# A change to a kernel

A Trainium2 kernel in Tile. Each change is traced through the code before it is run; then its result is given, and at the end why.

## The inputs

From the reference program:

~~~python
D_MODEL = 1024
BATCH = 1
SEQ = 1024
DEPTH = 1
CHUNK = 64
HEAD_DIM = 64
A_HEADS = 4
A_LEFT_CHUNKS = 8
A_MAX_REL = 128
B_HEADS = 4
C_HEADS = 4
IDX_HEADS = 4
IDX_DIM = 64
TOPK_MAX = 256
N_BRANCH = 3
MIX_W = 256
D_FF = 2816
CONV_W = 3
Q_BLOCK = 128
ROPE_THETA = 10000.0
EPS = 1e-6
NEG = -1e30
COL_SIZES = (MIX_W, MIX_W, MIX_W,
             MIX_W, MIX_W, MIX_W, B_HEADS,
             MIX_W, HEAD_DIM, HEAD_DIM,
             IDX_HEADS * IDX_DIM, IDX_DIM, IDX_HEADS,
             N_BRANCH * D_MODEL)
N_IN = sum(COL_SIZES)
kernel_name = "hybrid_streaming_encoder"
_drawn_inputs = setup_inputs
def setup_inputs(seed: int = 0) -> dict:
    key = jax.random.key(seed)
    ks = jax.random.split(key, 16)
    f32 = jnp.float32
    nrm = lambda k, shape, s: jax.random.normal(k, shape, f32) * s
    return {
        'x': nrm(ks[0], (BATCH, SEQ, D_MODEL), 1.0),
        'c': nrm(ks[1], (BATCH, D_MODEL), 1.0),
        'w_ada': nrm(ks[2], (DEPTH, D_MODEL, 6 * D_MODEL), D_MODEL ** -0.5),
        'b_ada': nrm(ks[3], (DEPTH, 6 * D_MODEL), 0.01),
        'norm_g': 1.0 + nrm(ks[4], (DEPTH, 4, D_MODEL), 0.05),
        'w_in': nrm(ks[5], (DEPTH, D_MODEL, N_IN), D_MODEL ** -0.5),
        'b_gate': nrm(ks[6], (DEPTH, N_BRANCH, D_MODEL), 0.01),
        'rel_table': nrm(ks[7], (DEPTH, A_HEADS, 2 * A_MAX_REL + 1), 0.2),
        'b_forget': jax.random.uniform(ks[8], (DEPTH, B_HEADS), f32, 1.0, 4.0),
        'w_branch': nrm(ks[9], (DEPTH, N_BRANCH, MIX_W, D_MODEL), MIX_W ** -0.5),
        'w_out': nrm(ks[10], (DEPTH, D_MODEL, D_MODEL), D_MODEL ** -0.5),
        'w_up': nrm(ks[11], (DEPTH, D_MODEL, 2 * D_FF), D_MODEL ** -0.5),
        'conv_w': nrm(ks[12], (DEPTH, CONV_W, D_FF), CONV_W ** -0.5),
        'conv_b': nrm(ks[13], (DEPTH, D_FF), 0.01),
        'w_down': nrm(ks[14], (DEPTH, D_FF, D_MODEL), D_FF ** -0.5),
    }
def setup_inputs(seed=0):
    import zlib
    import numpy as np
    out = dict(_drawn_inputs(seed))
    spreads = {}
    factors = {'b_ada': 2.851, 'b_gate': 28.165, 'rel_table': 4.098, 'conv_b': 8.0}
    for name, (base, spread) in spreads.items():
        noise = np.random.default_rng([zlib.crc32(name.encode()), seed]).standard_normal(out[name].shape)
        drawn = base * np.exp(spread * noise) if base else spread * noise
        out[name] = __import__('jax').numpy.asarray(drawn.astype(out[name].dtype))
    for name, factor in factors.items():
        out[name] = (out[name] * factor).astype(out[name].dtype)
    return out
~~~

## The kernel

This version passes the check below. Parts that the changes do not touch are left out, as marked.

~~~python
from contextlib import ExitStack
import concourse.bass as bass
import concourse.tile as tile
from concourse import mybir
from concourse._compat import with_exitstack
F32 = mybir.dt.float32
F32R = mybir.dt.float32r
BF = mybir.dt.bfloat16
I32 = mybir.dt.int32
AF = mybir.ActivationFunctionType
OP = mybir.AluOpType
PSUM = bass.MemoryType.PSUM
DRAM = bass.MemoryType.DRAM
P = 128
S = 1024
D = 1024
KD = D // P
NB = S // P
HALF = 512
DH = 64
NF = 2816 // P
N_IN = 5320
TOPK = 256
EPS = 1e-6
N_RAW, N_E, N_K4, N_B4, N_STK, N_PT, N_BI, N_P4 = 3, 5, 9, 7, 4, 2, 1, 12
AHEAD = 1
N_T2 = 3
PRIO_S = 0
N_LATE = 2
D_AHEAD = 2
D_LOAD = 2
YG_POOL = (2, 2, 2, 2, 2, 2, 2, 1)
D_POOL = (2, 4, 5)
PRIO_N = 60
N_BANKS = {"d": 2, "s": 3, "n": 3}
N_EARLY = 12
RATE_IDX = 0.3
PRIO = 0
FPRIO = 30
PULLS = (1, 0.7, 0.7, 1.25, 1.25, 0, 0)
RATES = (0.45,) * 6
NEG = -1e30
C_QA, C_KA, C_VA = 0, 256, 512
C_QB, C_KB, C_VB, C_FB = 768, 1024, 1280, 1536
C_QC, C_KC, C_VC = 1540, 1796, 1860
C_QI, C_KI, C_WI, C_ZG = 1924, 2180, 2244, 2248
@with_exitstack
def encoder_layer(ctx: ExitStack, tc: tile.TileContext, x, w_ada, w_in, w_branch, w_out, w_up, w_down,
                  vec_a, vec_c, rel_pad, b_forget, cos_t, sin_t, out, dbg=None):
    nc = tc.nc
    act = nc.scalar
    dve = nc.vector
    pool = nc.gpsimd
    pe = nc.tensor
    def dump(name, ap):
        if dbg and name in dbg:
            nc.sync.dma_start(dbg[name], ap)
    const = ctx.enter_context(tc.tile_pool(name="const", bufs=1))
    hp = ctx.enter_context(tc.tile_pool(name="hp", bufs=2))
    rawp = ctx.enter_context(tc.tile_pool(name="rawp", bufs=N_RAW))
    w4p = ctx.enter_context(tc.tile_pool(name="w4p", bufs=4))
    k4p = ctx.enter_context(tc.tile_pool(name="k4p", bufs=N_K4))
    small = ctx.enter_context(tc.tile_pool(name="small", bufs=4))
    psum = ctx.enter_context(tc.tile_pool(name="psum", bufs=2, space=PSUM))
    dram = ctx.enter_context(tc.tile_pool(name="dram", bufs=1, space=DRAM))
    x1_spill = dram.tile([S, D], F32, name="x1_spill")
    y_spill = dram.tile([3, 2, P, S], F32, name="y_spill")
    qc_spill = dram.tile([2, P, S], F32, name="qc_spill")
    M_spill = dram.tile([KD, P, 2, S], F32, name="M_spill")
    u_spill = dram.tile([NF, P, S], F32, name="u_spill")
    gate_spill = dram.tile([N_EARLY, P, S], F32, name="gate_spill")
    hh = hp.tile([P, KD, S], F32R, tag="h", name="hh")
    hl = hp.tile([P, KD, S], F32R, tag="h", name="hl")
    def raw4(name, shape=(P, 1024), dt=F32):
        return rawp.tile(list(shape), dt, tag="raw", name=name, bufs=N_RAW)
    def e4(name, shape=(P, 1024), dt=F32):
        return rawp.tile(list(shape), dt, tag="e", name=name, bufs=N_E)
    def k4(name, dt=F32, shape=(P, 1024)):
        return k4p.tile(list(shape), dt, tag="k4", name=name)
    def w4(name, shape):
        return w4p.tile(list(shape), F32R, tag="w4", name=name)
    def bank(tag, name):
        return psum.tile([P, HALF], F32, tag=tag, name=name, bufs=N_BANKS[tag])
    def sm(name, cols=1, dt=F32):
        return small.tile([P, cols], dt, tag=f"sm{cols}", name=name, bufs=40 if cols == 1 else 6)
    scp = ExitStack()
    sc_pool = scp.enter_context(tc.tile_pool(name="scores", bufs=1))
    bf_b = sc_pool.tile([P, 4], F32, name="bf_b")
    far = sc_pool.tile([P, 4], F32, name="far")
    boot = ExitStack()
    bootp = boot.enter_context(tc.tile_pool(name="boot", bufs=1))
    va = bootp.tile([112, P], F32, name="va")
    nc.sync.dma_start(va, vec_a)
    vc = bootp.tile([88, P], F32, name="vc")
    nc.sync.dma_start(vc, vec_c)
    dist = bootp.tile([P, P], I32, name="dist")
    pool.iota(dist, pattern=[[1, P]], base=0, channel_multiplier=-1)
    summ = bootp.tile([P, P], I32, name="summ")
    pool.iota(summ, pattern=[[1, P]], base=-(P - 1), channel_multiplier=1)
    ident = const.tile([P, P], F32, name="ident")
    dve.tensor_scalar(ident, dist, 0.0, None, op0=OP.is_equal)
    cmask = sc_pool.tile([P, 2 * P], F32, name="cmask")
    flip, upper = cmask[:, 0:P], cmask[:, P:]
    dve.tensor_scalar(flip, summ, 0.0, None, op0=OP.is_equal)
    dve.tensor_scalar(upper, dist, 0.0, None, op0=OP.is_ge)
    ident_r = sc_pool.tile([P, P], F32R, name="ident_r")
    dve.tensor_scalar(ident_r, dist, 0.0, None, op0=OP.is_equal)
    future = sc_pool.tile([P, P], F32R, name="future")
    dve.tensor_scalar(future, dist, 0.0, NEG, op0=OP.is_gt, op1=OP.mult)
    ones = sc_pool.tile([P, P], F32, name="ones")
    dve.memset(ones, 1.0)
    one = const.tile([P, 1], F32, name="one")
    dve.memset(one, 1.0)
    mhalf = const.tile([P, 1], F32, name="mhalf")
    dve.memset(mhalf, -0.5)
    cols = const.tile([P, 112], F32, name="cols")
    ccol = const.tile([P, 88], F32, name="ccol")
    pc = bank("n", "pc")
    pe.transpose(pc[:, 0:112], va, ident[0:112, 0:112])
    pe.transpose(pc[:, 128:216], vc, ident[0:88, 0:88])
    dve.tensor_copy(cols, pc[:, 0:112])
    dve.tensor_copy(ccol, pc[:, 128:216])
    boot.close()
    b_ada = cols[:, 0:48]
    norm_g = cols[:, 48:80]
    c_raw = cols[:, 80:88]
    gate_b = const.tile([P, 24], F32, name="gate_b")
    dve.tensor_scalar(gate_b, cols[:, 88:112], 0.5, None, op0=OP.mult)
    c_act = const.tile([P, KD], F32, name="c_act")
    act.activation(c_act, c_raw, AF.Tanh, scale=0.5)
    dve.scalar_tensor_tensor(c_act, c_act, 1.0, c_raw, op0=OP.add, op1=OP.mult)
    dve.tensor_scalar(c_act, c_act, 0.5, None, op0=OP.mult)
    mod = const.tile([P, 48], F32, name="mod")
    mod_b1 = const.tile([P, 48], F32, name="mod_b1")
# ... lines 135 to 137 left out
    mod_g = const.tile([P, 48], F32, name="mod_g")
# ... lines 139 to 141 left out
    def ada_load(srcs, alloc):
        wv = w_ada.rearrange("(k p) c -> p k c", p=P)
        raw = [alloc(f"ada_raw{g}", (P, 4, 2, P)) for g in range(2)]
        for g in range(2):
            ks_ = slice(4 * g, 4 * g + 4)
            if srcs[1] == srcs[0] + 1:
                nc.sync.dma_start(raw[g].rearrange("p k t c -> p k (t c)"), wv[:, ks_, srcs[0] * P:(srcs[0] + 2) * P])
            else:
                for j, u in enumerate(srcs):
                    nc.sync.dma_start(raw[g][:, :, j, :], wv[:, ks_, u * P:(u + 1) * P])
        return [raw[k // 4][:, k % 4] for k in range(KD)]
    def ada_steps(per_k):
        acc = small.tile([P, 2, 2, P], F32, tag="ada_acc", name="ada_acc", bufs=1)
        for k in range(KD):
            if k < 2:
                dve.tensor_scalar(acc[:, k], per_k[k], c_act[:, k:k + 1], None, op0=OP.mult)
            else:
                dve.scalar_tensor_tensor(acc[:, k % 2], per_k[k], c_act[:, k:k + 1], acc[:, k % 2],
                                         op0=OP.mult, op1=OP.add)
            yield acc
    def ada_end(srcs, acc):
        pm = bank("n", "ada_ps")
        for j, t in enumerate(srcs):
            for h in range(2):
                pe.matmul(pm[:, j:j + 1], acc[:, h, j], one, start=(h == 0), stop=(h == 1))
        for j, t in enumerate(srcs):
            last = dve.scalar_tensor_tensor(mod[:, t:t + 1], pm[:, j:j + 1], mod_b1[:, t:t + 1],
                                            mod_g[:, t:t + 1], op0=OP.add, op1=OP.mult)
        return last
    def ada_piece(srcs, per_k):
        for acc in ada_steps(per_k):
            pass
        ada_end(srcs, acc)
    def rstd_of(ss, name):
        v = sm(name)
        dve.tensor_scalar(v, ss, 1.0 / D, EPS, op0=OP.mult, op1=OP.add)
        r = sm(name + "r")
        pool.tensor_tensor(r, v, mhalf, op=OP.pow)
        return r
    def split(raw_ap, shape, name, eng=None, alloc=None):
        hi = (alloc or w4)(name + "h", shape)
        lo = (alloc or w4)(name + "l", shape)
        act.activation(hi, raw_ap, AF.Copy)
        (eng or dve).tensor_tensor(lo, raw_ap, hi.bitcast(F32), op=OP.subtract)
        return hi, lo
    def load_cols(w, c0, name, alloc=raw4, n=P):
        raw = alloc(name, (P, KD, P))
        nc.sync.dma_start(raw[:, :, 0:n], w[:, c0:c0 + n].rearrange("(k p) c -> p k c", p=P))
        return raw
    def mm_steps(o, wh, wl, hf):
        ts_ = slice(hf * HALF, (hf + 1) * HALF)
        for k in range(KD):
            if k:
                yield
            pe.matmul(o, wh[:, k], hh[:, k, ts_], start=(k == 0), stop=False)
            pe.matmul(o, wh[:, k], hl[:, k, ts_], start=False, stop=False)
            pe.matmul(o, wl[:, k], hh[:, k, ts_], start=False, stop=(k == KD - 1))
    def mm_feat(o, wh, wl, hf):
        for _ in mm_steps(o, wh, wl, hf):
            pass
    scores = {b: sc_pool.tile([P, P * (b + 1)], F32, name=f"sc{b}") for b in range(2, NB)}
    vC = sc_pool.tile([P, NB, DH], F32, name="vC")
    wi = sc_pool.tile([P, NB, 4], F32, name="wi")
    fb = sc_pool.tile([P, NB, 4], F32, name="fb")
    logf = sc_pool.tile([P, NB, 4], F32, name="logf")
    ab = sc_pool.tile([P, NB, 4], F32, name="ab")
    junk = k4("junk", BF, (P, 2048))
    junk_d, junk_a = junk[:, 0:1024], junk[:, 1024:]
    p1 = ExitStack()
    b4p = p1.enter_context(tc.tile_pool(name="b4p", bufs=N_B4))
    def b4(name, shape=(P, 1024), dt=F32):
        return b4p.tile(list(shape), dt, tag="b4", name=name)
    def b4r(name, shape=(P, 1024)):
        return b4(name, shape, F32R)
    k4_any = lambda n, shape: k4(n, F32, shape)
    ada_in = {0: ada_load((0, 8), k4_any)}
    xn = []
    for t in range(NB):
        xt = (e4 if t < N_E else k4 if t < 7 else b4)(f"x{t}")
        nc.sync.dma_start(xt, x[t * P:(t + 1) * P, :])
        xn.append(xt)
    raw_qi = [load_cols(w_in, C_QI + j * P, f"raw_qi{j}", raw4 if j else b4) for j in range(2)]
    ada_in[1] = ada_load((1, 9), raw4)
    raw_kk = b4("raw_kk", (P, KD, P))
    for o, cc, n in ((0, C_KC, 64), (64, C_KI, 64)):
        nc.sync.dma_start(raw_kk[:, :, o:o + n], w_in[:, cc:cc + n].rearrange("(k p) c -> p k c", p=P))
    nc.sync.dma_start(bf_b, bass.AP(tensor=b_forget.tensor, offset=b_forget.offset, ap=[[0, P], [1, 4]]))
    nc.sync.dma_start(far, bass.AP(tensor=rel_pad.tensor, offset=rel_pad.offset + 2 * P,
                                   ap=[[0, P], [rel_pad.shape[1], 4], [1, 1]]))
    for k in range(2, 4):
        ada_in[k] = ada_load((k, 8 + k), k4_any if k % 2 == 0 else raw4)
    g0 = []
    g0_ps = [[bank("d", "g0_0a"), bank("d", "g0_0b")], [bank("s", "g0_1a"), bank("s", "g0_1b")],
             [bank("s", "g0_2a"), bank("n", "g0_2b")]]
    h32 = {}
    def x_norm(t):
        ss = sm(f"ss{t}")
        act.activation(junk_a, xn[t], AF.Square, accum_out=ss)
        r = rstd_of(ss, f"r{t}")
        dve.tensor_scalar(xn[t], xn[t], r, None, op0=OP.mult)
    turned = {}
    def g0_turn(k, hf):
        pt = bank("n", f"xT{k}_{hf}")
        for t in range(4):
            pe.transpose(pt[:, t * P:(t + 1) * P], xn[hf * 4 + t][:, k * P:(k + 1) * P], ident)
        turned[k, hf] = pt
    def g0_hi(k, hf):
        if not hf:
            h32[k] = b4(f"h32_{k}")
        hs = slice(hf * HALF, (hf + 1) * HALF)
        act.activation(h32[k][:, hs], turned[k, hf], AF.Identity, bias=mod[:, k:k + 1], scale=mod[:, 8 + k:9 + k])
        act.activation(hh[:, k, hs], h32[k][:, hs], AF.Copy)
    def g0_lo(k, hf):
        hs = slice(hf * HALF, (hf + 1) * HALF)
        pool.tensor_tensor(hl[:, k, hs], h32[k][:, hs], hh[:, k, hs].bitcast(F32), op=OP.subtract)
    def g0_mm(k, m, lo):
        wh, wl = g0[m]
        for hf in range(2):
            ts_ = slice(hf * HALF, (hf + 1) * HALF)
            o = g0_ps[m][hf]
            if lo:
                pe.matmul(o, wh[:, k], hl[:, k, ts_], start=False, stop=(k == KD - 1))
            else:
                pe.matmul(o, wh[:, k], hh[:, k, ts_], start=(k == 0), stop=False)
                pe.matmul(o, wl[:, k], hh[:, k, ts_], start=False, stop=False)
    def wqi(j):
        g0.append(split(raw_qi[j], (P, KD, P), f"wqi{j}"))
    E = mybir.EngineType
    with tc.manual_schedule(engines={E.Activation, E.DVE, E.Pool, E.PE}):
        for acc in ada_steps(ada_in[0]):
            pass
# ... lines 273 to 285 left out
        for k in range(KD):
# ... lines 287 to 289 left out
            if k + 1 < KD:
# ... lines 291 to 296 left out
                else:
                    for acc in steps:
                        pass
                    g0.append(split(raw_kk, (P, KD, P), "wkk", alloc=lambda n, sh: k4(n, F32R, sh)))
                if k + 4 < KD:
                    ada_in[k + 4] = ada_load((k + 4, 12 + k), k4_any if k % 2 == 0 else raw4)
            else:
                for hf in range(2):
# ... lines 305 to 312 left out
            for m in range(3):
                g0_mm(k, m, True)
    cos = k4("cos")
    sin = k4("sin")
    nc.sync.dma_start(cos, cos_t)
    nc.sync.dma_start(sin, sin_t)
    raw_m = raw4("raw_m", (P, KD, P))
    for o, cc, n in ((0, C_VC, 64), (64, C_WI, 4), (68, C_FB, 4)):
        nc.sync.dma_start(raw_m[:, :, o:o + n], w_in[:, cc:cc + n].rearrange("(k p) c -> p k c", p=P))
    wm2 = split(raw_m[:, :, 0:72], (P, KD, 72), "wm2")
    dump("hh", hh.bitcast(F32))
    def rope(halves, name, scale, alloc):
        z = alloc("z_" + name)
        zs = b4("zs_" + name)
        for hf in range(2):
            act.activation(z[:, hf * HALF:(hf + 1) * HALF], halves[hf], AF.Copy, scale=scale)
        for q in range(4):
            nc.sync.dma_start(zs[q * 32:q * 32 + 32], z[(q ^ 1) * 32:(q ^ 1) * 32 + 32])
        dve.tensor_tensor(z, z, cos, op=OP.mult)
        pool.tensor_tensor(zs, zs, sin, op=OP.mult)
        dve.tensor_tensor(z, z, zs, op=OP.add)
        return z
    def stack_q(alloc, z, off, name, eng=None):
        q = alloc(name)
        own, oth = slice(off, off + 64), slice(64 - off, 128 - off)
        act.activation(q[own], z[own], AF.Copy)
        (eng or dve).tensor_tensor(q[oth], z[own], q[own].bitcast(F32), op=OP.subtract)
        return q
    def stack_k(alloc, z, off, name, eng=None):
        k1 = stack_q(alloc, z, off, name + "1", eng)
        k2 = alloc(name + "2")
        nc.sync.dma_start(k2[0:64].bitcast(F32), k1[64:128].bitcast(F32))
        nc.sync.dma_start(k2[64:128].bitcast(F32), k1[0:64].bitcast(F32))
        return k1, k2
    def qk(o, q, ks, qb, k0, n, masked=False):
        qs = q[:, qb * P:(qb + 1) * P]
        pe.matmul(o[:, 0:n], qs, ks[0][:, k0:k0 + n], start=True, stop=False)
        if masked:
            pe.matmul(o[:, n - P:n], ident_r, future, start=False, stop=False)
        pe.matmul(o[:, 0:n], qs, ks[1][:, k0:k0 + n], start=False, stop=True)
    z_qi = [rope(g0_ps[m], f"qi{m}", 1.0, b4) for m in range(2)]
    z_kk = rope(g0_ps[2], "kk", 1.0, k4)
    dump("z_qi0", z_qi[0])
    dump("z_kk", z_kk)
# ... lines 357 to 371 left out
    def v_weights(c0, name, alloc):
        ws = []
        for g in range(2):
            raw = raw4(f"raw_{name}{g}", (P, 4, 256))
            nc.sync.dma_start(raw, w_in[g * 512:(g + 1) * 512, c0:c0 + 256].rearrange("(k p) c -> p k c", p=P))
            ws.append(split(raw, (P, 4, 256), f"{name}{g}", pool, alloc))
        return ws
    def v_tiles(name):
        return [k4(f"{name}{g}", F32, (P, 4, 256)) for g in range(2)]
    def v_steps(ws, v, t, name):
        o = bank("d", f"{name}ps{t}")
        tk = slice(t * P, (t + 1) * P)
        for k in range(KD):
            if k and k % 2 == 0:
                yield
            hi, lo = ws[k // 4]
            pe.matmul(o[:, 0:256], hh[:, k, tk], hi[:, k % 4], start=(k == 0), stop=False)
            pe.matmul(o[:, 0:256], hh[:, k, tk], lo[:, k % 4], start=False, stop=False)
            pe.matmul(o[:, 0:256], hl[:, k, tk], hi[:, k % 4], start=False, stop=(k == KD - 1))
        act.activation(v[t // 4][:, t % 4], o[:, 0:256], AF.Copy)
        yield
    def m_tile(c0, name, evac):
        def prep():
            return split(load_cols(w_in, c0, "raw_" + name), (P, KD, P), "w" + name, pool)
        def steps(w):
            for hf in range(2):
                o = bank("d", f"{name}_{hf}")
                yield from mm_steps(o, w[0], w[1], hf)
                evac(o, hf)
                yield
        return prep, steps
    def z_tile(c0, name, scale, into, key):
        def evac(o, hf):
            if not hf:
                into[key] = k4("z_" + name)
            act.activation(into[key][:, hf * HALF:(hf + 1) * HALF], o, AF.Copy, scale=scale)
        return m_tile(c0, name, evac)
    def run_all(items, marks):
        w = items[0][0]()
        for n, (_, steps) in enumerate(items):
            w_next = items[n + 1][0]() if n + 1 < len(items) else None
            yield from steps(w)
            w = w_next
            marks.append(n)
    z_A, z_B, vA, vB, qc_parts = {}, {}, [], [], []
    def values(c0, name, into):
        def prep():
            return v_weights(c0, name, w4)
        def steps(ws):
            into.extend(v_tiles(name))
            for t in range(NB):
                yield from v_steps(ws, into, t, name)
        return prep, steps
    def gate(b, m, done):
        tg = []
        def evac(o, hf):
            if not hf:
                tg.append(k4(f"tg{b}_{m}"))
            act.activation(tg[0][:, hf * HALF:(hf + 1) * HALF], o, AF.Tanh, scale=0.5,
                           bias=gate_b[:, b * 8 + m:b * 8 + m + 1])
            if hf:
                done(tg[0])
        return m_tile(C_ZG + b * D + m * P, f"g{b}_{m}", evac)
    early = [i for i in range(3 * KD) if (i + 1) * N_EARLY // (3 * KD) > i * N_EARLY // (3 * KD)]
    def early_gate(i):
        return gate(early[i] // KD, early[i] % KD, lambda tg: nc.sync.dma_start(gate_spill[i], tg))
    def qc_tile(j):
        prep, steps = m_tile(C_QC + j * P, f"qc{j}", lambda o, hf: qc_parts.append(o))
        def with_rope(w):
            yield from steps(w)
            nc.sync.dma_start(qc_spill[j], rope(qc_parts[-2:], f"qc{j}", DH ** -0.5, b4))
        return prep, with_rope
    def z_AB(z, cq, ck, j, n):
        return [z_tile(cq + j * P, f"q{n}{j}", 1.0, z, f"q{j}"),
                z_tile(ck + j * P, f"k{n}{j}", DH ** -0.5, z, f"k{j}")]
# ... lines 447 to 455 left out
    def tick(n_tiles):
        fill["due"] += n_tiles * fill["rate"]
        while fill["due"] >= 1.0:
            fill["due"] -= 1.0
            with tc.high_priority(-FPRIO):
                next(fill["steps"], None)
    def drain(n_items):
        while len(marks) < n_items and next(fill["steps"], 0) != 0:
            pass
    k_idx = stack_k(b4r, z_kk, 64, "ki")
    def idx_q(h):
        return stack_q(b4r, z_qi[h // 2], (h % 2) * 64, f"qi{h}")
    q_next = idx_q(0)
    fill["rate"] = RATE_IDX
    for h in range(4):
        q_idx = q_next
        for b in range(NB - 1, 1, -1):
            n = P * (b + 1)
            w_h = wi[:, b, h:h + 1]
            for c0 in range(0, n, HALF):
# ... lines 476 to 481 left out
                else:
                    rl = e4(f"rl{b}_{h}", (P, HALF))
                    act.activation(rl[:, 0:w], o[:, 0:w], AF.Relu)
                    dve.scalar_tensor_tensor(sc_, rl[:, 0:w], w_h, sc_, op0=OP.mult, op1=OP.add)
# ... lines 486 to 499 left out
    TB = list(range(2, NB))
    on_act = {6, 4, 3}
    lim = sc_pool.tile([P, 6], F32, name="lim")
# ... lines 503 to 505 left out
    cnt = sc_pool.tile([P, 6], F32, name="cnt")
    hit = sc_pool.tile([P, 6], I32, name="hit")
    res = sc_pool.tile([P, 6], I32, name="res")
    thr = sc_pool.tile([P, 6], I32, name="thr")
    def count_below(j, b):
        n = P * (b + 1)
        t_f = thr.bitcast(F32)[:, j:j + 1]
        if b in on_act:
            act.activation(junk_a[:, 0:n], scores[b], AF.Sign, scale=-1.0, bias=t_f, accum_out=cnt[:, j:j + 1])
        else:
            dve.tensor_scalar(junk_d[:, 0:n], scores[b], t_f, None, op0=OP.is_lt, op1=OP.add,
                              accum_out=cnt[:, j:j + 1])
    def select_keys():
        sgn = sc_pool.tile([P, 6], F32, name="sgn")
# ... lines 520 to 535 left out
        below = sc_pool.tile([P, 6], F32, name="below")
        res_f = res.bitcast(F32)
        mag = sc_pool.tile([P, 6], F32, name="mag")
# ... lines 539 to 549 left out
        for j, b in enumerate(TB):
            n = P * (b + 1)
            t_f = res_f[:, j:j + 1]
            gtq = k4(f"gtq{b}", BF, (P, 2048))
            gt = gtq[:, 0:1024]
            eq = gtq[:, 1024:2048]
            cs = k4(f"cs{b}")
            dve.tensor_scalar(gt[:, 0:n], scores[b], t_f, None, op0=OP.is_gt, op1=OP.add, accum_out=below[:, j:j + 1])
            dve.tensor_scalar(eq[:, 0:n], scores[b], t_f, None, op0=OP.is_equal)
# ... lines 559 to 567 left out
    def pull(n=1.0):
        owed[0] += n
        while owed[0] >= 1.0:
            owed[0] -= 1.0
            next(background, None)
# ... lines 573 to 578 left out
    stk = p2.enter_context(tc.tile_pool(name="stk", bufs=N_STK))
    ptp = p2.enter_context(tc.tile_pool(name="ptp", bufs=N_PT))
    vhp = p2.enter_context(tc.tile_pool(name="vhp", bufs=1))
    bip = p2.enter_context(tc.tile_pool(name="bip", bufs=N_BI))
    def stk_t(n):
        return stk.tile([P, 1024], F32R, tag="stk", name=n)
    def bias_t(n):
        return bip.tile([P, 1024], F32, tag="bias", name=n)
# ... lines 587 to 590 left out
    cum = sc_pool.tile([P, NB, 4], F32, name="cum")
    tot = sc_pool.tile([P, NB, 4], F32, name="tot")
# ... lines 593 to 599 left out
    def soft(hd, g):
# ... lines 601 to 603 left out
        for i in blocks:
            j0 = hd["first"](i)
            n = P * (i + 1 - j0)
            e = e4(f"{name}e{i}")
            mx = None
            bias = hd["bias"](i, n)
# ... lines 610 to 631 left out
    def weigh(hd, g, probs):
# ... lines 633 to 635 left out
        for j in range(probs[blocks[0]][1], blocks[1] + 1):
            jobs.append((j, [u for u, i in enumerate(blocks) if probs[i][1] <= j <= i]))
        acc = bank("n", f"{name}y{g}")
        pairs = [jobs[a:a + 2] for a in range(0, len(jobs), 2)]
        pairs.sort(key=lambda pr: not any(len(qs) == 2 for _, qs in pr))
        n_todo = len(jobs)
        n_mm = 0
        for a, pr in enumerate(pairs):
# ... lines 644 to 646 left out
            tick(sum(len(qs) for _, qs in pr))
            for j, qs in sorted(pr, key=lambda r: -len(r[1])):
                c0 = pos
                for u in qs:
                    e, j0 = probs[blocks[u]]
                    pe.transpose(pt[:, pos:pos + P], e[:, (j - j0) * P:(j - j0 + 1) * P], ident)
                    pos += P
                segs.append((j, qs, c0, pos))
            ph = ptp.tile([P, HALF], F32R, tag="ph", name=f"{name}ph{g}_{a}")
            pl = ptp.tile([P, HALF], F32R, tag="pl", name=f"{name}pl{g}_{a}")
# ... lines 657 to 667 left out
    def v_split(pieces, name):
        t = vhp.tile([P, NB, P], F32R, tag="vhl", name=name)
        for ap, b0 in pieces:
            nb = ap.shape[1]
            act.activation(t[:, b0:b0 + nb, 0:64], ap, AF.Copy)
            pool.tensor_tensor(t[:, b0:b0 + nb, 64:128], ap, t[:, b0:b0 + nb, 0:64].bitcast(F32), op=OP.subtract)
        return t
    def head_A(h):
        ba = bias_t(f"ba{h}")
        hk = raw4(f"hk{h}", (P, 2, P))
        rp = rel_pad[h]
        for d in range(2):
# ... lines 680 to 684 left out
        act.activation(ba[:, 3 * P:4 * P], pt[:, P:2 * P], AF.Copy)
        with tc.issue_after(start_end.ins):
            dve.tensor_copy(ba[:, 0:3 * P], far[:, h:h + 1].to_broadcast([P, 3 * P]))
        pool.memset(ba[0:64, 4 * P + 64:5 * P], NEG)
        pool.memset(ba[64:128, 0:64], NEG)
        off = (h % 2) * 64
        return dict(name=f"A{h}", off=off, causal=False, first=lambda i: max(0, i - 4),
                    bias=lambda i, n: ba[:, 5 * P - n:5 * P],
                    q=stack_q(stk_t, z_A[f"q{h // 2}"], off, f"Aq{h}", pool),
                    ks=stack_k(stk_t, z_A[f"k{h // 2}"], off, f"Ak{h}", pool),
                    v=lambda: v_split([(vA[g][:, :, h * 64:h * 64 + 64], g * 4) for g in range(2)], f"Av{h}"))
    def head_B(h):
        nb_ = bias_t(f"nb{h}")
# ... lines 698 to 702 left out
        off = (h % 2) * 64
        return dict(name=f"B{h}", off=off, causal=True, first=lambda i: 0,
                    bias=lambda i, n: nb_[:, 0:n],
                    q=stack_q(stk_t, z_B[f"q{h // 2}"], off, f"Bq{h}", pool),
                    ks=stack_k(stk_t, z_B[f"k{h // 2}"], off, f"Bk{h}", pool),
                    v=lambda: v_split([(vB[g][:, :, h * 64:h * 64 + 64], g * 4) for g in range(2)], f"Bv{h}"))
    C = {}
    def head_C(h):
# ... lines 711 to 714 left out
        if h % 2 == 0:
            C["z"] = k4(f"z_qc{h // 2}")
            nc.sync.dma_start(C["z"], qc_spill[h // 2])
        off = (h % 2) * 64
        def values():
            if h == 0:
                C["v"] = v_split([(vC[:, :, :], 0)], "Cv")
            return C["v"]
        return dict(name=f"C{h}", off=off, causal=False, first=lambda i: 0,
                    bias=lambda i, n: (cmask[:, P:], cmask)[i] if i < 2 else scores[i],
                    q=stack_q(stk_t, C["z"], off, f"Cq{h}", pool), ks=C["ks"], v=values)
    heads = [(f, h) for f in (head_A, head_B, head_C) for h in range(4)]
    needs = {(head_A, 2): n_first + 2, (head_B, 0): need_B0, (head_B, 2): need_B2}
    pending = []
    def finish_one():
        hd, g, probs = pending.pop(0)
        with tc.high_priority(PRIO):
            weigh(hd, g, probs)
        if g == 3 and hd["off"]:
            nc.sync.dma_start(y_spill[hd["yi"][0], hd["yi"][1]], hd["y"])
    nxt = None
    y_cur = None
    for n_h, (f, h) in enumerate(heads):
        hd = nxt or f(h)
        if h % 2 == 0:
            y_cur = k4(f"y{n_h // 2}")
        fill["rate"] = RATES[n_h // 2]
        hd["y"], hd["yi"] = y_cur, (n_h // 4, (h // 2))
        hd["vhl"] = hd["v"]()
        for g in range(4):
            with tc.high_priority(PRIO):
                pending.append((hd, g, soft(hd, g)))
            if g == 3 and n_h + 1 < len(heads):
                drain(needs.get(heads[n_h + 1], 0))
# ... lines 749 to 760 left out
    def late_gate(b, m):
        got = []
        prep, steps = gate(b, m, got.append)
        for _ in steps(prep()):
            pass
        return got[0]
# ... lines 767 to 771 left out
    p4p = p3.enter_context(tc.tile_pool(name="p4p", bufs=N_P4))
    def p4(name, shape=(P, 1024), dt=F32):
        return p4p.tile(list(shape), dt, tag="p4", name=name)
    def p4r(name, shape=(P, 1024)):
        return p4(name, shape, F32R)
    ada_todo = [(a, a + 1) for v in (2, 3, 4) for a in range(v * 8, v * 8 + 8, 2)]
    ada_next = None
    M = [None] * KD
    for b in range(3):
        y_s = []
        for j in range(2):
            yt = k4(f"yb{b}_{j}")
            nc.sync.dma_start(yt, y_spill[b, j])
            y_s.append(split(yt, (P, S), f"y{b}_{j}", alloc=lambda n, sh: e4(n, sh, F32R)))
        for m in range(KD):
            wb = p4r(f"wb{b}_{m}", (P, 2, 2, P))
            rb = raw4(f"wbr{b}_{m}", (P, 2, P))
            nc.sync.dma_start(rb, w_branch[b][:, m * P:(m + 1) * P].rearrange("(k p) c -> p k c", p=P))
            act.activation(wb[:, 0], rb, AF.Copy)
            dve.tensor_tensor(wb[:, 1], rb, wb[:, 0].bitcast(F32), op=OP.subtract)
            if b * KD + m in early:
                tg = k4(f"tgb{b}_{m}")
                nc.sync.dma_start(tg, gate_spill[early.index(b * KD + m)])
            else:
# ... lines 796 to 810 left out
            if b == 2:
                mh = k4(f"Mh{m}", F32R)
                act.activation(mh, M[m], AF.Copy, scale=0.5)
                dve.scalar_tensor_tensor(M[m].bitcast(F32R), M[m], 0.5, mh.bitcast(F32), op0=OP.mult, op1=OP.subtract)
                nc.sync.dma_start(M_spill[m][:, 0], mh.bitcast(F32))
                nc.sync.dma_start(M_spill[m][:, 1], M[m])
            if b or m:
                if ada_next is not None:
                    ada_piece(*ada_next)
                ada_next = None
                if ada_todo:
                    a = ada_todo.pop(0)
                    ada_next = (a, ada_load(a, k4_any))
    p3.close()
    opp = ctx.enter_context(tc.tile_pool(name="opp", bufs=3))
    def t2(name, shape=(P, HALF)):
        return opp.tile(list(shape), F32, tag="t2", name=name, bufs=N_T2)
    def mod_row(v, halves, banks=None):
        for g in range(2):
            o = banks[g] if banks else bank("s", f"row{v}_{g}")
            for k in range(4):
                c = v * 8 + g * 4 + k
                pe.transpose(o[:, k * P:(k + 1) * P], mod[:, c:c + 1].to_broadcast([P, P]), ident)
            act.activation(halves[g], o, AF.Copy)
    def proj_tokens(n_k, operand, w, blocks, banks, name, stagger, engs):
        tags = iter(banks)
        o = [[bank(next(tags), f"{name}o{t}{e}") for e in range(2)] for t in range(len(blocks))]
        ts_ = slice(blocks[0] * P, (blocks[-1] + 1) * P)
        ops = []
        for k in range(n_k):
            raw = raw4(f"{name}raw{k}", (P, D))
            nc.sync.dma_start(raw, w[k * P:(k + 1) * P, :])
            wh, wl = split(raw, (P, D), f"{name}w{k}", engs[k % len(engs)])
            s = operand(k, ts_)
            ops.append((s, wh, wl))
            if k < n_k - stagger:
                steps = [(k, t) for t in range(len(blocks))]
            elif k < n_k - 1:
                continue
            else:
                steps = [(kk, t) for t in range(len(blocks)) for kk in range(n_k - stagger, n_k)]
            for kk, t in steps:
                s_, wh_, wl_ = ops[kk]
                tk = slice(t * P, (t + 1) * P)
                for e in range(2):
                    es = slice(e * HALF, (e + 1) * HALF)
                    pe.matmul(o[t][e], s_[:, 0, tk], wh_[:, es], start=(kk == 0), stop=False)
                    pe.matmul(o[t][e], s_[:, 0, tk], wl_[:, es], start=False, stop=False)
                    pe.matmul(o[t][e], s_[:, 1, tk], wh_[:, es], start=False, stop=(kk == n_k - 1))
        return o
    def normed(o, g_row, x1, tmp, name):
        ss2 = sm(name + "ss2", 2)
        for e in range(2):
            act.activation(tmp[:, e * HALF:(e + 1) * HALF], o[e], AF.Square, accum_out=ss2[:, e:e + 1])
        ss = sm(name + "ss")
        dve.tensor_tensor(ss, ss2[:, 0:1], ss2[:, 1:2], op=OP.add)
        r = rstd_of(ss, name)
        for e in range(2):
            es = slice(e * HALF, (e + 1) * HALF)
            dve.scalar_tensor_tensor(tmp[:, es], o[e], r, g_row[:, es], op0=OP.mult, op1=OP.mult)
        dve.tensor_tensor(x1, x1, tmp, op=OP.add)
    G1 = k4("G1")
    mod_row(2, (G1[:, 0:HALF], G1[:, HALF:]))
    big = [hp.tile([P, 2, 2, 4, 4, P], F32R, tag="h", name=f"big{j}") for j in range(2)]
    left = {"A11": big[0][:, 0], "A12": big[0][:, 1], "A22": big[1][:, 0], "S1": big[1][:, 1]}
    for n in ("S2", "S4", "S3"):
        left[n] = opp.tile([P, 2, 4, 4, P], F32R, tag="left", name=f"left_{n}")
    def put_left(name, src, i, eng):
        t = left[name]
        act.activation(t[:, 0, i], src, AF.Copy)
        eng.tensor_tensor(t[:, 1, i], src, t[:, 0, i].bitcast(F32), op=OP.subtract)
    h_even = [None]
    def second_norm(x1, xn2, tb):
        ss = sm(f"s2_{tb}")
        act.activation(xn2, x1, AF.Square, accum_out=ss)
        r = rstd_of(ss, f"n2_{tb}")
        dve.tensor_scalar(xn2, x1, r, None, op0=OP.mult)
        h32 = k4(f"h2_{tb}", F32, (P, KD, P))
        for g in range(2):
            pt = bank("n", f"xT2_{tb}_{g}")
            for kk in range(4):
                k = g * 4 + kk
                pe.transpose(pt[:, kk * P:(kk + 1) * P], xn2[:, k * P:(k + 1) * P], ident)
            for kk in range(4):
                k = g * 4 + kk
                if kk % 2:
                    act.activation(h32[:, k], pt[:, kk * P:(kk + 1) * P], AF.Identity,
                                   bias=mod[:, 24 + k:25 + k], scale=mod[:, 32 + k:33 + k])
                else:
                    dve.tensor_scalar(h32[:, k], pt[:, kk * P:(kk + 1) * P], mod[:, 32 + k:33 + k],
                                      mod[:, 24 + k:25 + k], op0=OP.mult, op1=OP.add)
        i = tb // 2
        lo, hi = h32[:, 0:4], h32[:, 4:8]
        if tb % 2 == 0:
            h_even[0] = h32
            put_left("A11", lo, i, dve)
            put_left("A12", hi, i, pool)
            return
        even = h_even[0]
        s = {n: t2(f"{n}_{i}", (P, 4, P)) for n in ("S1", "S2", "S3", "S4")}
        dve.tensor_tensor(s["S1"], lo, hi, op=OP.add)
        pool.tensor_tensor(s["S3"], even[:, 0:4], lo, op=OP.subtract)
        put_left("A22", hi, i, pool)
        dve.tensor_tensor(s["S2"], s["S1"], even[:, 0:4], op=OP.subtract)
        put_left("S1", s["S1"], i, dve)
        dve.tensor_tensor(s["S4"], even[:, 4:8], s["S2"], op=OP.subtract)
        put_left("S2", s["S2"], i, dve)
        put_left("S4", s["S4"], i, dve)
        put_left("S3", s["S3"], i, pool)
    w0, w1, w2, cb = (ccol[:, a * NF:(a + 1) * NF] for a in range(4))
    k4_first = lambda n, shape, dt: k4(n, dt, shape)
    w4_first = lambda n, shape, dt: w4(n, shape)
    R0 = dict(B11=e4, B21=e4, T1=e4, T2=w4_first, B22=w4_first, T3=k4_first, T4=k4_first)
    def up_weights(f):
        wa = load_cols(w_up, f * P, f"ua{f}")
        wg = load_cols(w_up, NF * P + f * P, f"ug{f}")
        b11, b21, b12, b22 = wa[:, 0:4], wa[:, 4:8], wg[:, 0:4], wg[:, 4:8]
        ta = w4p.tile([P, 2, 4, P], F32, tag="w4", name=f"ta{f}")
        tb = w4p.tile([P, 2, 4, P], F32, tag="w4", name=f"tb{f}")
        T1, T2, T3, T4 = ta[:, 0], ta[:, 1], tb[:, 0], tb[:, 1]
        r = {}
        def put(name, src, eng):
            if f:
                t = k4(f"r{name}_{f}", F32R, (P, 2, 4, P))
            else:
                t = R0[name](f"r{name}_{f}", (P, 2, 4, P), F32R)
            act.activation(t[:, 0], src, AF.Copy)
            eng.tensor_tensor(t[:, 1], src, t[:, 0].bitcast(F32), op=OP.subtract)
            r[name] = t
        put("B11", b11, dve)
        pool.tensor_tensor(T1, b12, b11, op=OP.subtract)
        put("B21", b21, dve)
        pool.tensor_tensor(T2, b22, T1, op=OP.subtract)
        put("T1", T1, dve)
        put("T2", T2, dve)
        put("B22", b22, pool)
        pool.tensor_tensor(T3, b22, b12, op=OP.subtract)
        put("T3", T3, dve)
        pool.tensor_tensor(T4, b21, T2, op=OP.subtract)
        put("T4", T4, dve)
        return r
    def merged(k, ts_):
        n = ts_.stop - ts_.start
        s = e4(f"m{k}_{ts_.start}", (P, 2, HALF), F32R)
        nc.sync.dma_start(s[:, :, 0:n].bitcast(F32), M_spill[k][:, :, ts_])
        return s
    late = []
    for n_p, blocks in enumerate(((0, 1, 2), (3, 4, 5), (6, 7))):
        o3 = proj_tokens(KD, merged, w_out, blocks, "ddsssn", f"wo{n_p}", 2, (pool, dve))
        for args in late:
            second_norm(*args)
        late = []
        if n_p == 2:
            r_first = up_weights(0)
        for t, tb in enumerate(blocks):
            x1 = k4(f"x1_{tb}")
            nc.sync.dma_start(x1, x[tb * P:(tb + 1) * P, :])
            xn2 = k4(f"xn2_{tb}")
            with tc.high_priority(PRIO_N if n_p == 2 else 0):
                normed(o3[t], G1, x1, xn2, f"n1_{tb}")
            nc.sync.dma_start(x1_spill[tb * P:(tb + 1) * P, :], x1)
            late.append((x1, xn2, tb))
    for args in late:
        with tc.high_priority(PRIO_S):
            second_norm(*args)
    def product(o, l, r, first, last, c0, c1):
        oc = o[:, c0:c1].rearrange("p (i c) -> p i c", c=P)
        for k in range(4):
            lh, ll = (left[l][:, j, c0 // P:c1 // P, k] for j in range(2))
            pe.matmul(oc, r[:, 0, k], lh, start=(first and k == 0), stop=False, skip_group_check=True)
            pe.matmul(oc, r[:, 0, k], ll, start=False, stop=False, skip_group_check=True)
            pe.matmul(oc, r[:, 1, k], lh, start=False, stop=(last and k == 3), skip_group_check=True)
    def up_tile(f, r, parts):
        X, Y, V = bank("d", f"X{f}"), bank("s", f"Y{f}"), bank("n", f"V{f}")
        a, g = e4(f"a{f}"), e4(f"g{f}")
        for n_part, (c0, c1) in enumerate(parts):
            def view(t, odd):
                t = t.rearrange("p (i two c) -> p i two c", two=2, c=P)
                return t[:, c0 // P:c1 // P, odd]
            def ps(o):
                return o[:, c0:c1].rearrange("p (i c) -> p i c", c=P)
            p1, p5, u2 = (t2(f"{n}_{f}_{c0}") for n in ("p1", "p5", "u2"))
            product(X, "A11", r["B11"], True, True, c0, c1)
            act.activation(p1[:, c0:c1], X[:, c0:c1], AF.Copy)
            if n_part == 0:
                yield
            product(Y, "A12", r["B21"], True, True, c0, c1)
            dve.tensor_tensor(view(a, 0), ps(Y), ps(p1), op=OP.add)
            product(V, "S1", r["T1"], True, True, c0, c1)
            act.activation(p5[:, c0:c1], V[:, c0:c1], AF.Copy)
            product(X, "S2", r["T2"], False, True, c0, c1)
            act.activation(u2[:, c0:c1], X[:, c0:c1], AF.Copy)
            product(V, "S4", r["B22"], False, True, c0, c1)
            dve.tensor_tensor(view(g, 0), ps(V), ps(u2), op=OP.add)
            product(X, "S3", r["T3"], False, True, c0, c1)
            dve.tensor_tensor(view(g, 1), ps(X), ps(p5), op=OP.add)
            if n_part == len(parts) - 1:
                yield
            product(X, "A22", r["T4"], False, True, c0, c1)
            act.activation(view(a, 1), ps(X), AF.Copy)
        cv = e4(f"cv{f}")
        act.activation(cv, a, AF.Identity, bias=cb[:, f:f + 1], scale=w2[:, f:f + 1])
        dve.scalar_tensor_tensor(cv[:, 1:], a[:, 0:S - 1], w1[:, f:f + 1], cv[:, 1:], op0=OP.mult, op1=OP.add)
        dve.scalar_tensor_tensor(cv[:, 2:], a[:, 0:S - 2], w0[:, f:f + 1], cv[:, 2:], op0=OP.mult, op1=OP.add)
        act.activation(cv, cv, AF.Gelu_apprx_tanh)
        pool.tensor_tensor(cv, cv, g, op=OP.mult)
        nc.sync.dma_start(u_spill[f], cv)
    r = r_first
    before = None
    for f in range(NF):
        tile_ = up_tile(f, r, [(0, 3 * P), (3 * P, HALF)] if f == 0 else [(0, HALF)])
        next(tile_)
        if before is not None:
            for _ in before:
                pass
        if f + 1 < NF:
            r = up_weights(f + 1)
        next(tile_)
        before = tile_
        if f in (2, 4, 6, 8):
            ada_piece((38 + f, 39 + f), ada_load((38 + f, 39 + f), raw4))
    for _ in before:
        pass
    ring = hp.tile([P, KD, S], F32R, tag="h", name="ring")
    acc = hp.tile([P, NB, S], F32, tag="h", name="acc")
    a2_ring, s12, s34 = (opp.tile([P, 4, S], F32, tag="left", name=n) for n in ("a2_ring", "s12", "s34"))
    XB = [bank(t, f"X_{i}") for i, t in enumerate("ddss")]
    VB = [bank(t, f"V_{i}") for i, t in enumerate("snnn")]
    n_left = 0
    def left_slot():
        nonlocal n_left
        n_left += 1
        return ring[:, n_left % KD].rearrange("p (a b) -> p a b", a=2)
    def side(t, odd):
        return t.rearrange("p (i two c) -> p i two c", two=2, c=P)[:, :, odd]
    def left_split(src, eng):
        t = left_slot()
        hi, lo = (t[:, j].rearrange("p (i c) -> p i c", c=P) for j in range(2))
        act.activation(hi, src, AF.Copy)
        eng.tensor_tensor(lo, src, hi.bitcast(F32), op=OP.subtract)
        return t
    def right_split(src, eng, name, alloc=None):
        t = alloc(name, (P, 2, HALF)) if alloc else k4(name, F32R, (P, 2, HALF))
        act.activation(t[:, 0], src, AF.Copy)
        eng.tensor_tensor(t[:, 1], src, t[:, 0].bitcast(F32), op=OP.subtract)
        return t
    ORDER = (("A11", "B11"), ("A12", "B21"), ("S1", "T1"), ("S2", "T2"), ("S4", "B22"), ("S3", "T3"), ("A22", "T4"))
    def down_load(f, alloc_u, alloc_w):
        u = alloc_u(f"u{f}")
        nc.sync.dma_start(u, u_spill[f])
        w = alloc_w(f"wd{f}")
        nc.sync.dma_start(w, w_down[f * P:(f + 1) * P, :])
        return u, w
    w4_raw = lambda n: w4p.tile([P, S], F32, tag="w4", name=n)
    loaded = {}
    def chunk_load(c):
        for k in range(2):
            loaded[c, 0, k] = down_load(4 * c + k, e4 if c else (lambda n: a2_ring[:, k]), raw4)
        for k in range(2):
            loaded[c, 1, k] = down_load(4 * c + 2 + k, lambda n: a2_ring[:, (2 * c + 2 + k) % 4], w4_raw)
    def prepared(c):
        src = [{}, {}]
        for k in range(2):
            (u1, wa), (u2, wb) = loaded[c, 0, k], loaded[c, 1, k]
            src[k].update(A11=side(u1, 0), A21=side(u1, 1), A12=side(u2, 0), A22=side(u2, 1),
                          B11=wa[:, 0:HALF], B12=wa[:, HALF:], B21=wb[:, 0:HALF], B22=wb[:, HALF:])
        def total(k, t, j, name, a, b, op):
            o = t[:, j]
            if name[0] == "S":
                o = o.rearrange("p (i c) -> p i c", c=P)
            (pool if c else dve).tensor_tensor(o, src[k][a], src[k][b], op=op)
            src[k][name] = o
        tmp = [dict(S12=view2(s12[:, k]), T12=view2(s12[:, 2 + k]), S34=view2(s34[:, k]), T34=view2(s34[:, 2 + k]))
               for k in range(2)]
        for n, (l, r) in enumerate(ORDER):
            ops = []
            for k in range(2):
                if l == "S1":
                    total(k, tmp[k]["S12"], 0, "S1", "A21", "A22", OP.add)
                    total(k, tmp[k]["T12"], 0, "T1", "B12", "B11", OP.subtract)
                elif l == "S2":
                    total(k, tmp[k]["S12"], 1, "S2", "S1", "A11", OP.subtract)
                    total(k, tmp[k]["S34"], 1, "S3", "A11", "A21", OP.subtract)
                    total(k, tmp[k]["T12"], 1, "T2", "B22", "T1", OP.subtract)
                elif l == "S4":
                    total(k, tmp[k]["S34"], 0, "S4", "A12", "S2", OP.subtract)
                elif l == "S3":
                    total(k, tmp[k]["T34"], 0, "T3", "B22", "B12", OP.subtract)
                elif l == "A22":
                    total(k, tmp[k]["T34"], 1, "T4", "B21", "T2", OP.subtract)
                ops.append((left_split(src[k][l], dve),
                            right_split(src[k][r], pool if n in D_POOL else dve, f"{r}_{c}_{k}")))
            yield ops
    N_C = 5
    def view2(t):
        return t.rearrange("p (a b) -> p a b", a=2)
    def all_prepared():
        for c in range(N_C):
            yield from prepared(c)
    C = {n: [acc[:, 2 * i + o, e * HALF:(e + 1) * HALF] for i in range(4)]
         for n, o, e in (("C11", 0, 0), ("C12", 0, 1), ("C21", 1, 0), ("C22", 1, 1))}
    PLAN = ((XB, True, "C11"), (VB, True, "C11"), (VB, True, "C22"), (XB, False, "C12"), (VB, False, "C12"),
            (XB, False, "C22"), (XB, False, "C21"))
    fin = []
    def final_operands():
        for j, (u, w) in enumerate(last_in):
            fin.append(([left_split(side(u, 0), dve)],
                        [right_split(w[:, e * HALF:(e + 1) * HALF], dve, f"wl{j}_{e}",
                                     None if j else w4) for e in range(2)]))
        for j, (u, w) in enumerate(last_in):
            fin[j][0].append(left_split(side(u, 1), dve))
    def final_block(tb, banks):
        xr = (e4 if tb % 3 else raw4)(f"xf{tb}")
        nc.sync.dma_start(xr, x1_spill[tb * P:(tb + 1) * P, :])
        ss2 = sm(f"n3_{tb}ss2", 2)
        i, odd = tb // 2, tb % 2
        y, yg, sq = acc[:, tb], s34[:, i], s12[:, 1 + i % 3]
        for e in range(2):
            o = banks[e]
# ... lines 1130 to 1137 left out
            act.activation(sq[:, es], y[:, es], AF.Square, accum_out=ss2[:, e:e + 1])
            (pool if e < YG_POOL[tb] else dve).tensor_tensor(yg[:, es], y[:, es], G2[e], op=OP.mult)
        ss = sm(f"n3_{tb}ss")
        dve.tensor_tensor(ss, ss2[:, 0:1], ss2[:, 1:2], op=OP.add)
        r = rstd_of(ss, f"n3_{tb}")
        for e in range(2):
            es = slice(e * HALF, (e + 1) * HALF)
            dve.scalar_tensor_tensor(xr[:, es], yg[:, es], r, xr[:, es], op0=OP.mult, op1=OP.add)
            nc.sync.dma_start(out[tb * P:(tb + 1) * P, es], xr[:, es])
    chunk_load(0)
    preps = all_prepared()
# ... lines 1149 to 1151 left out
    for c in range(N_C):
        for n, (banks, starts, into) in enumerate(PLAN):
            if n == D_LOAD:
                if c + 1 < N_C:
                    chunk_load(c + 1)
                else:
                    last_in = [down_load(4 * N_C + j, e4, raw4) for j in range(2)]
            nxt_ = next(preps, None)
            if nxt_ is not None:
                ready.append(nxt_)
            ops = ready.pop(0)
            for i in range(4):
# ... lines 1164 to 1185 left out
def rope_tables():
    import numpy as np
    f32 = np.float32
    inv = np.power(f32(10000.0), -np.arange(0, DH, 2, dtype=f32) / f32(DH)).astype(f32)
    ang = (np.arange(S, dtype=f32)[:, None] * inv[None, :]).astype(f32)
    c, s = np.cos(ang).astype(f32).T, np.sin(ang).astype(f32).T
    return np.concatenate([c, c, c, c]).copy(), np.concatenate([-s, s, -s, s]).copy()
# ... lines 1193 to 1205 left out
def kernel(**inputs):
# ... lines 1207 to 1209 left out
    nc = bacc.Bacc("TRN2", target_bir_lowering=False, num_devices=1)
    arrays, args = {}, {}
    for name, a in host_arrays(inputs).items():
        arrays[f"in_{name}"] = np.ascontiguousarray(a)
        args[name] = nc.dram_tensor(f"in_{name}", a.shape, mybir.dt.from_np(a.dtype), kind="ExternalInput").ap()
    args["out"] = nc.dram_tensor("out_0", (S, D), F32, kind="ExternalOutput").ap()
    with tile.TileContext(nc) as tc:
        encoder_layer(tc, **args)
    r = run_bass_kernel_spmd(nc, [arrays], core_ids=[0])
    return r.results[0]["out_0"].reshape(1, S, D)
~~~

## The check

Each version is built for the chip and then run in the instruction-level simulator with its race detector on. The run must end, and the outputs must be finite and agree with the reference within bounds. A version can fail by a data race, a semaphore race, a deadlock, NaN or inf, wrong values, a read of memory that it has not written, or a refusal by the build. The simulator fills memory that was never written with NaN and refuses most reads of bytes that still belong to an earlier tile. Tile gives a tile its slot at its first write; tiles of one tag take their slots in the order in which the code first writes them, while other ready work may be reordered; a deadlock over slots is found when the kernel is built. The race detector takes semaphore waits and drains, with what follows from them, as order. Queue order serves between TensorE's matmuls and transposes, except in the row-tile case below; on another engine it does not order a compute instruction's write after an earlier compute instruction's read, whatever the distance. It also counts as data races, when nothing orders them, two engines on one PSUM bank and 32-partition quadrant, reads included; two matmuls from different row tiles of one tiling mode into one bank and quadrant; and two Pool instructions in which different Q7 cores both read or both write the same 16 partitions, the cores being counted from each operand's start partition. A wait on an engine's compute instruction covers its earlier compute instructions. Most reads of SBUF or PSUM bytes last written under another tensor's name are refused, padding included.

## Change 1, to the kernel above

~~~diff
--- before.py
+++ after.py
@@ -25,6 +25,8 @@
 N_RAW, N_E, N_K4, N_B4, N_STK, N_PT, N_BI, N_P4 = 3, 5, 9, 7, 4, 2, 1, 12
 AHEAD = 1
 N_T2 = 3
+N_FIRST = 1
+UP_POS = 3
 PRIO_S = 0
 N_LATE = 2
 D_AHEAD = 2
@@ -918,9 +920,8 @@
         put_left("S4", s["S4"], i, dve)
         put_left("S3", s["S3"], i, pool)
     w0, w1, w2, cb = (ccol[:, a * NF:(a + 1) * NF] for a in range(4))
-    k4_first = lambda n, shape, dt: k4(n, dt, shape)
     w4_first = lambda n, shape, dt: w4(n, shape)
-    R0 = dict(B11=e4, B21=e4, T1=e4, T2=w4_first, B22=w4_first, T3=k4_first, T4=k4_first)
+    R0 = dict(B11=e4, B21=e4, T1=e4, T2=w4_first, B22=w4_first, T3=e4, T4=e4)
     def up_weights(f):
         wa = load_cols(w_up, f * P, f"ua{f}")
         wg = load_cols(w_up, NF * P + f * P, f"ug{f}")
@@ -957,19 +958,24 @@
     late = []
     for n_p, blocks in enumerate(((0, 1, 2), (3, 4, 5), (6, 7))):
         o3 = proj_tokens(KD, merged, w_out, blocks, "ddsssn", f"wo{n_p}", 2, (pool, dve))
-        for args in late:
+        done = []
+        for args in late[:3 if n_p < 2 else N_FIRST]:
             second_norm(*args)
-        late = []
-        if n_p == 2:
+        if UP_POS == n_p == 2:
             r_first = up_weights(0)
         for t, tb in enumerate(blocks):
             x1 = k4(f"x1_{tb}")
             nc.sync.dma_start(x1, x[tb * P:(tb + 1) * P, :])
             xn2 = k4(f"xn2_{tb}")
-            with tc.high_priority(PRIO_N if n_p == 2 else 0):
-                normed(o3[t], G1, x1, xn2, f"n1_{tb}")
+            normed(o3[t], G1, x1, xn2, f"n1_{tb}")
             nc.sync.dma_start(x1_spill[tb * P:(tb + 1) * P, :], x1)
-            late.append((x1, xn2, tb))
+            done.append((x1, xn2, tb))
+        if n_p == 2:
+            for args in late[N_FIRST:]:
+                second_norm(*args)
+        late = done
+    if UP_POS == 3:
+        r_first = up_weights(0)
     for args in late:
         with tc.high_priority(PRIO_S):
             second_norm(*args)
~~~

### Trace

**Step 1. The diff, hunk by hunk.**
- Constants: `N_FIRST = 1`, `UP_POS = 3` are new. `N_E` stays 5, `N_K4` 9, `N_T2` 3; w4p has `bufs=4`.
- `R0`: `T3` and `T4` of weight tile 0 move from tag "k4" to tag "e". `k4_first` is removed.
- Loop over `n_p`: second norms of blocks 4 and 5 move behind the `normed` calls of blocks 6 and 7. `late` is rebuilt through `done`. The `PRIO_N` priority goes.
- `up_weights(0)` moves out of `n_p == 2` to after the loop, before `second_norm` of blocks 6 and 7. It touches tags raw, w4 and e.

**Step 2. Names and control flow.** `if UP_POS == n_p == 2` means `3 == n_p and n_p == 2`, which is never true. `if UP_POS == 3: r_first = up_weights(0)` runs once, so `r = r_first` is defined. `k4_first` occurs in the printed code only in the old `R0`. `put` calls `R0[name](f"r{name}_{f}", (P, 2, 4, P), F32R)`, which fits `e4(name, shape, dt)`. The tile has 2*4*128 = 1024 elements of 4 bytes, the same 4096 bytes as an e tile, so the pool does not grow. This closes.

**Step 3. Are all blocks still normalised, in the right order?**
- n_p=0: `late` is [], and `done` becomes blocks 0, 1, 2.
- n_p=1: `late[:3]` does 0, 1, 2, and `done` becomes 3, 4, 5.
- n_p=2: `late[:1]` does 3, then `normed` handles 6 and 7, then `late[1:]` does 4 and 5, and `late = done` holds 6 and 7.
- After the loop: 6, 7.

The sequence is 0..7. `h_even[0]` is h2_2 when block 3 runs, h2_4 for 5 and h2_6 for 7. The pairs are intact and every slice of `left` is written before the products.

**Step 4. Do the nine k4 slots suffice in the new order?** At the start of the last group's norms the live tiles are G1, x1_3..5, xn2_3..5 and h2_2, which is 8; h2_3 makes 9. After block 3's norm, x1_3, xn2_3, h2_2 and h2_3 have their last readers, leaving G1, x1_4, xn2_4, x1_5, xn2_5, which is 5. x1_6, xn2_6, x1_7 and xn2_7 bring it to 9. Then h2_4 needs a slot. x1_4 is last read by `dve.tensor_scalar(xn2, x1, r, ...)` and by the spill DMA, both ahead of h2_4's first write and independent of it. h2_5 can take the slot of xn2_4, whose transposes feed h2_4 and do not need h2_5. For 6 and 7, G1 and older tiles are free as well. No cycle arises in k4. T3 and T4 no longer add two there.

**Step 5. w4 and raw for `up_weights(0)`.** w4 holds ta0, tb0, rT2_0 and rB22_0: four of four. The projection's wh and wl tiles end with their matmuls, which wait for nothing in `up_weights(0)`. raw takes ua0 and ug0 of three. The second norms of 6 and 7 take neither tag, so these allocations close.

**Step 6. Tag e through `up_weights(0)`.** First writes come in the order of `put`: B11, B21, T1, (T2, B22 in w4), T3, T4. The e tiles are therefore rB11_0, rB21_0, rT1_0, rT3_0 and rT4_0: five tiles against `N_E` = 5. The earlier users, `merged` tiles m0..m7 of the last group, are released by the projection matmuls, so all five get slots. Afterwards no e slot is free until one of these five has its last reader. Under the old `R0` only three were e tiles, leaving two.

**Step 7. The next e tiles.** `up_tile(0)` makes `a, g = e4(f"a{f}"), e4(f"g{f}")` and later `cv`. Since f == 0, the parts are `[(0, 3 * P), (3 * P, HALF)]`. Part 0 covers columns 0:384, part 1 covers 384:512.

Part 0 runs as follows:
- `product(X, "A11", r["B11"], ...)`, then ScalarE copies to p1.
- `product(Y, "A12", r["B21"], ...)`, then `dve.tensor_tensor(view(a, 0), ps(Y), ps(p1), op=OP.add)`: the first write of a0, its slot request.
- `V`, `X`, `V` products, then `view(g, 0)`: the first write of g0.
- `product(X, "S3", r["T3"], ...)`, then `view(g, 1)` from X.
- `product(X, "A22", r["T4"], ...)`, then `act.activation(view(a, 1), ps(X), AF.Copy)`.

Part 1 repeats all seven products with the same `r` dictionary.

**Step 8. Can one of the five slots be released before a0's first write?** Every weight tile is read again in part 1. The last reader of rB11_0 is part 1's `product(X, "A11", r["B11"], True, True, c0, c1)`; rB21_0, rT1_0, rT3_0 and rT4_0 have later ones there. So a0 waits at least for part 1's first product.

**Step 9. Could that product be scheduled ahead of a0, since other ready work may be reordered?** It writes bank X, the same PSUM tile that part 0 reads through ScalarE into `view(a, 1)`. The columns are disjoint (384:512 against 0:384), but the bank and partitions are the same. Such a pair of two engines must be kept apart by bank and quadrant, as the Trainium skill's PSUM page states, and Tile orders same-bank pairs within a tensor. The product therefore waits for the ScalarE read of X that writes a0.

The chain before it is also fixed: part 0's A22 product adds into columns 0:384 only after VectorE has read them for `view(g, 1)`, and g0 needs a slot behind a0. The cycle is: a0's slot, part 1's read of an e weight tile, completion of part 0's reads of X, a0 and g0. No member can go first.

**Step 10. Does the old code close the same count?** There, e held rB11, rB21, rT1, a0 and g0: exactly five through both parts. `cv0` is first written after part 1, when the weight tiles have been read. The count agrees with `N_E` = 5. With the new `R0` the need is seven live e tiles for five slots.

**Step 11. Does the later `up_weights(1)` or any DMA relieve this?** `up_weights(1)` uses k4, raw and w4 with f = 1 and comes after the first `next(tile_)`. It reads none of the five tiles. Left-out lines 1130 to 1185 belong to the down projection and come later. Nothing frees an e slot.

**Step 12. Remaining places.** Removing `high_priority(PRIO_N)` alters preference only. S1..S4 over three t2 slots keep their local order: S4 can take S1's slot once S2's total and `put_left("S1", ...)` have read it. No new engine or operand form appears, and no order between accesses is removed.

**Step 13. Weighing.** The reordering of norms and the move of `up_weights(0)` hold. The move of T3 and T4 to tag "e" does not: five weight tiles fill the five slots and stay live across both parts of f = 0, while part 0 must write a0 and g0. This does not depend on the schedule, and slot cycles are found when the kernel is built. The forecast is a deadlock over tag "e".

Verdict before the run: it deadlocks (chance of passing: 4 in 100).

### Result

The version deadlocked.

~~~text
DeadlockException: Deadlock detected!
Tile a0_9090 (needed by I-9151, InstTensorTensor from kernel.py::1004) is waiting for a slot of tag 'e' of pool 'rawp' (bufs=5); all of that tag's slots are held by rB11_0_8988, rB21_0_8992, rT1_0_8996, rT3_0_9006, rT4_0_9010.
Tile X2_9435 (needed by I-9443, InstMatmult from kernel.py::986) is waiting for a slot of tag 'd' of pool 'psum' (bufs=2); all of that tag's slots are held by X0_9087, X1_9298.
Tile rB11_3_9482 (needed by I-9483, InstActivation from kernel.py::938) is waiting for a slot of tag 'k4' of pool 'k4p' (bufs=9); all of that tag's slots are held by rB11_2_9345, rB22_1_9128, rB22_2_9359, rT2_1_9125, rT2_2_9356, rT3_1_9132, rT3_2_9363, rT4_1_9136, rT4_2_9367.
Tile ada_ps_9585 (needed by I-9586, InstMatmult from kernel.py::168) is waiting for a slot of tag 'n' of pool 'psum' (bufs=3); all of that tag's slots are held by V0_9089, V1_9300, V2_9437.
Tile ug4_9635 (needed by I-9636, InstDMACopy from kernel.py::191) is waiting for a slot of tag 'raw' of pool 'rawp' (bufs=3); all of that tag's slots are held by ua3_9476, ua4_9633, ug3_9478.
If the tiles on a line above must be live at the same time, raise bufs= for their tag or give some of them another tag.
  line 1222, in kernel: with tile.TileContext(nc) as tc:
~~~

## Trying a fix

Steps 6 to 10 found this: `a0` waits for tag "e" (`bufs=5`), held by `rB11_0`, `rB21_0`, `rT1_0`, `rT3_0` and `rT4_0`. The `R0` line set it off. Since `a0` and `g0` need two slots, `T3` and `T4` must both leave; "k4" has room.

~~~diff
--- before.py
+++ after.py
@@ -922,5 +922,6 @@
     w0, w1, w2, cb = (ccol[:, a * NF:(a + 1) * NF] for a in range(4))
     w4_first = lambda n, shape, dt: w4(n, shape)
-    R0 = dict(B11=e4, B21=e4, T1=e4, T2=w4_first, B22=w4_first, T3=e4, T4=e4)
+    k4_first = lambda n, shape, dt: k4(n, dt, shape)
+    R0 = dict(B11=e4, B21=e4, T1=e4, T2=w4_first, B22=w4_first, T3=k4_first, T4=k4_first)
     def up_weights(f):
         wa = load_cols(w_up, f * P, f"ua{f}")
~~~

Tag "e" again carries three weight tiles plus `a0` and `g0`, five of five. The risk moves to "k4": `rT3_0` and `rT4_0` now precede `h2_6` and `h2_7`. With `x1_6`, `xn2_6`, `x1_7` and `xn2_7` that is eight of nine, since `G1`, `h2_4` and `h2_5` end without needing later tiles. Seven tiles of `up_weights(1)` plus these two make nine, as before the change. A pass is likely; the moved norms remain untried. Chance of passing: 91 in 100.

The patched version passed the check.

The run confirms that three weight tiles with `a0` and `g0` fit tag "e", and that "k4" carries `rT3_0` and `rT4_0` in the new order; nothing was run on a chip. The patch cures the fault and gives up the `R0` part, so both tiles take "k4" slots ahead of `h2_6` and `h2_7`. `N_E = 7` would be another place, if SBUF has room. The moved norms passed only together with the moved `up_weights(0)`.

## Why change 1 failed

The deciding rule comes from the stated check: a tile takes its slot at its first write, and a cycle over slots is found when the kernel is built. Before the change, T3 and T4 of weight tile 0 were on tag "k4", which left two e slots for the outputs that part 0 first writes while the weights stay live for part 1.

On a chip. The build stops while the instructions are being ordered, so no program exists and nothing reaches a chip.

The trace in hindsight. Steps 6 to 9 decided it, and they hold; so does step 10's count of the earlier `R0`.

The failing build settles that part 1's products could not free a slot ahead of a0. The patched version keeps `N_FIRST = 1` and passes, so step 4's order closes in "k4" even with T3 and T4 back on that tag. No second fault appeared.

To carry over. When a change moves tiles to another pool tag, count every tile of that tag live together at the tightest point. Where a loop body runs in several parts, count an operand as live until the last part that reads it, and add the outputs that must be written before that read can run.
